# A change to a kernel

A Trainium2 kernel in Tile. Each change is traced through the code before it is run; then its result is given, and at the end why.

## The inputs

From the reference program:

~~~python
D_MODEL = 1024
BATCH = 1
SEQ = 128
DEPTH = 2
DEC_BATCH = 1
DEC_SEQ = 512
PAST_LEN = 256
GRID_W = 64
N_HEADS = 16
HEAD_DIM = D_MODEL // N_HEADS
ATTN_SCALE = HEAD_DIM ** -0.5
WIN_ROWS = 8
WIN_COLS = 16
Q_BLOCK = 128
D_LRU = D_MODEL
LRU_BLOCKS = 8
LRU_BLOCK_W = D_LRU // LRU_BLOCKS
CONV_W = 4
LRU_C = 8.0
D_FF = -(-(8 * D_MODEL) // (3 * 256)) * 256
N_MOD = 6
N_ATTN = (DEPTH + 1) // 2
N_LRU = DEPTH // 2
RMS_EPS = 1e-6
NEG_INF = -1e30
kernel_name = 'hybrid_na_rglru_flow_step'
_drawn_inputs = setup_inputs
def setup_inputs(seed: int = 0) -> dict:
    key = jax.random.key(seed)
    ks = jax.random.split(key, 32)
    f32 = jnp.float32
    def nrm(k, shape, scale):
        return jax.random.normal(k, shape, f32) * scale
    D = D_MODEL
    u = jax.random.uniform(ks[20], (N_LRU, 2, D_LRU), f32, 0.9, 0.999)
    a0 = u ** (1.0 / LRU_C)
    return {
        'x_prompt': nrm(ks[0], (BATCH, SEQ, D), 1.0),
        'x_sample': nrm(ks[1], (DEC_BATCH, DEC_SEQ, D), 1.0),
        'c': nrm(ks[2], (DEC_BATCH, D), 1.0),
        'cache_k': nrm(ks[3], (DEC_BATCH, N_ATTN, PAST_LEN, N_HEADS, HEAD_DIM), 1.0),
        'cache_v': nrm(ks[4], (DEC_BATCH, N_ATTN, PAST_LEN, N_HEADS, HEAD_DIM), 1.0),
        'state_h': nrm(ks[5], (DEC_BATCH, N_LRU, 2, D_LRU), 0.5),
        'c_ctx': nrm(ks[6], (D,), 1.0),
        'norm_g': 1.0 + nrm(ks[7], (DEPTH, 2, D), 0.02),
        'w_mod': nrm(ks[8], (DEPTH, D, N_MOD * D), 0.5 * D ** -0.5),
        'b_mod': nrm(ks[9], (DEPTH, N_MOD * D), 0.02),
        'attn_w_qkv': nrm(ks[10], (N_ATTN, D, 3 * D), D ** -0.5),
        'attn_w_o': nrm(ks[11], (N_ATTN, D, D), D ** -0.5),
        'attn_rpb': nrm(ks[12], (N_ATTN, N_HEADS, 2 * WIN_ROWS - 1, 2 * WIN_COLS - 1), 0.1),
        'lru_w_in': nrm(ks[13], (N_LRU, D, 2 * D_LRU), D ** -0.5),
        'lru_conv_w': nrm(ks[14], (N_LRU, CONV_W, D_LRU), CONV_W ** -0.5),
        'lru_conv_b': nrm(ks[15], (N_LRU, D_LRU), 0.02),
        'lru_w_a': nrm(ks[16], (N_LRU, 2, LRU_BLOCKS, LRU_BLOCK_W, LRU_BLOCK_W), LRU_BLOCK_W ** -0.5),
        'lru_b_a': nrm(ks[17], (N_LRU, 2, D_LRU), 0.02),
        'lru_w_i': nrm(ks[18], (N_LRU, 2, LRU_BLOCKS, LRU_BLOCK_W, LRU_BLOCK_W), LRU_BLOCK_W ** -0.5),
        'lru_b_i': nrm(ks[19], (N_LRU, 2, D_LRU), 0.02),
        'lru_lam': jnp.log(a0) - jnp.log1p(-a0),
        'lru_w_out': nrm(ks[21], (N_LRU, D_LRU, D), D_LRU ** -0.5),
        'ffn_w_gu': nrm(ks[22], (DEPTH, D, 2 * D_FF), D ** -0.5),
        'ffn_w_down': nrm(ks[23], (DEPTH, D_FF, D), D_FF ** -0.5),
        'final_g': 1.0 + nrm(ks[24], (D,), 0.02),
    }
def setup_inputs(seed=0):
    import zlib
    import numpy as np
    out = dict(_drawn_inputs(seed))
    spreads = {}
    factors = {'norm_g': 3.054,
     'attn_rpb': 8.0,
     'lru_b_a': 22.344,
     'lru_b_i': 7.759,
     'final_g': 7.905,
     'cache_k': 8.0,
     'cache_v': 8.0}
    for name, (base, spread) in spreads.items():
        noise = np.random.default_rng([zlib.crc32(name.encode()), seed]).standard_normal(out[name].shape)
        drawn = base * np.exp(spread * noise) if base else spread * noise
        out[name] = __import__('jax').numpy.asarray(drawn.astype(out[name].dtype))
    for name, factor in factors.items():
        out[name] = (out[name] * factor).astype(out[name].dtype)
    return out
~~~

## The kernel

This version passes the check below. Parts that the changes do not touch are left out, as marked.

~~~python
from contextlib import ExitStack, contextmanager, nullcontext
import numpy as np
import concourse.bass as bass
import concourse.tile as tile
from concourse import mybir
from concourse.masks import make_identity
F32 = mybir.dt.float32
F32R = mybir.dt.float32r
AF = mybir.ActivationFunctionType
ALU = mybir.AluOpType
AX = mybir.AxisListType
P = 128
D = 1024
KT = D // P
NLAT = 512
NTOK = 640
NT = NTOK // P
CH = ((0, 320), (320, 640))
# ... lines 19 to 22 left out
HD = 64
# ... lines 24 to 31 left out
ORDERED = (mybir.EngineType.PE, mybir.EngineType.DVE, mybir.EngineType.Activation)
# ... lines 33 to 37 left out
HT = NTOK // 2
HB = KH * HT
DEH = 5
# ... lines 41 to 45 left out
def _lay(inp):
# ... lines 47 to 71 left out
    def tiles(w):
# ... lines 73 to 82 left out
        "wqk": tiles(wq[:, :2 * D]),
        "wv": wq[:, 2 * D:].reshape(2, 4, P, 4, VW).transpose(3, 0, 2, 1, 4),
        "wo": tiles(g["attn_w_o"][0]),
# ... lines 86 to 105 left out
class _Step:
    def __init__(self, ctx, nc, tc, i, o):
        self.ctx, self.nc, self.tc, self.i, self.o = ctx, nc, tc, i, o
        self.main = ctx.enter_context(tc.tile_pool(name="main", bufs=1))
        self.psum = ctx.enter_context(tc.tile_pool(name="psg", bufs=3, space=bass.MemoryType.PSUM))
        self.n, self.ng, self.nu = 0, 0, 0
        self.anchor, self.pbufs, self.lastq, self.whole, self.nraw = None, {}, {}, False, 2
    def nm(self, s):
        self.n += 1
        return f"{s}_{self.n}"
    def t(self, shape, dt, tag, bufs=1, pool=None):
        return (pool or self.main).tile(shape, dt, tag=tag, name=self.nm(tag), bufs=bufs)
    def ps(self, tag=None):
        tag = tag if tag in self.ptags else self.ptags[0]
        return self.pp.tile([P, 512], F32, tag=tag, name=self.nm(tag), bufs=self.pbufs[tag])
    def pg(self, mx=True):
        self.ng += 1
        if mx and self.share and "mx" in self.pbufs and self.ng % 5 in (1, 3):
            return self.ps("mx")
        return self.psum.tile([P, 512], F32, tag="mm", name=self.nm("mm"), bufs=3)
    @contextmanager
    def phase(self, name, **tags):
        with self.tc.tile_pool(name="ps" + name, bufs=1, space=bass.MemoryType.PSUM, reuse_waits="tile") as self.pp, \
                self.tc.tile_pool(name=name, bufs=1, reuse_waits="tile") as self.sb:
# ... lines 130 to 133 left out
        self.ptags, self.pbufs, self.share = list(tags), tags, True
    def big(self, dt=F32R, n=NTOK):
        return self.t([P, KT, NTOK + 2], dt, "big", 4)[:, :, 0:n]
    def unit(self, src, slot=None):
        nc = self.nc
        if not isinstance(src, tuple):
            _, a, b = src.shape
            raw = self.t([P, a, b], F32, "raw", 3)
            nc.sync.dma_start(raw, src)
        else:
            a, b = KT, P
        if slot is None:
            self.nu += 1
            slot = "x" if self.wx and self.nu % 2 == 0 else "m"
        if slot == "x":
            hi = self.t([P, a, b], F32R, "whx", self.wx, self.sb)
            lo = self.t([P, a, b], F32R, "wlx", self.wx, self.sb)
        else:
            hi = self.t([P, a, b], F32R, "whi", 3)
            lo = self.t([P, a, b], F32R, "wlo", 3)
        if isinstance(src, tuple):
            d = self.kept[src].rearrange("p (h k m) -> p h k m", h=2, k=KT)
            for h, w in enumerate((hi, lo)):
                nc.sync.dma_start(w.bitcast(F32), d[:, h])
        else:
            self.split(hi, lo, raw)
        return hi, lo
    def keep(self, todo, n):
        nc = self.nc
        for _ in range(min(n, len(todo))):
# ... lines 164 to 175 left out
        raw = self.t([P, 2, n, P], F32, "raw", 3)
        nc.sync.dma_start(raw, src.rearrange("f p k m -> p f k m"))
        hi = self.t([P, 2, n, P], F32R, "whx" if x else "whi", 3, self.sb if x else None)
        lo = self.t([P, 2, n, P], F32R, "wlx" if x else "wlo", 3, self.sb if x else None)
        self.split(hi, lo, raw)
        return [(hi[:, j], lo[:, j]) for j in range(2)]
    def ws(self, w, xhi, xlo, evac, fill=1, ch=CH):
        u = self.unit(w)
        self.fill(fill)
        for t0, t1 in ch:
            ps = self.chunk(u, xhi, xlo, t0, t1)
            if t1 > NTOK:
                self.bias = self.t([P, 2], F32, "bias", 8)
                self.nc.scalar.copy(self.bias, ps[:, NTOK - t0:])
                t1 = NTOK
            evac(t0, slice(t0, t1), ps[:, 0:t1 - t0])
    def chunk(self, u, xhi, xlo, t0, t1, mx=True, ps=None):
        nc = self.nc
        hi, lo = u
        nk = hi.shape[1]
        ps = (self.pg(mx) if ps is None else ps)[:, :t1 - t0]
        s = slice(t0, t1)
        for k in range(nk):
            nc.tensor.matmul(ps, hi[:, k], xhi[:, k, s], start=(k == 0), stop=False)
            nc.tensor.matmul(ps, hi[:, k], xlo[:, k, s], start=False, stop=False)
            nc.tensor.matmul(ps, lo[:, k], xhi[:, k, s], start=False, stop=(k == nk - 1))
        return ps
    def part(self, ps, u, xhi, xlo, ks, t0, t1):
        nc, s = self.nc, slice(t0, t1)
        hi, lo = u
        for k in ks:
            nc.tensor.matmul(ps, hi[:, k], xhi[:, k, s], start=(k == 0), stop=False)
            nc.tensor.matmul(ps, hi[:, k], xlo[:, k, s], start=False, stop=False)
            nc.tensor.matmul(ps, lo[:, k], xhi[:, k, s], start=False, stop=(k == KT - 1))
    def ast(self, w, xhi, xlo, evac):
        nc = self.nc
        us = []
# ... lines 213 to 239 left out
        self.AB[l, nsub, 0] = A
        B = self.t([P, 2, KT], F32, f"B{l}{nsub}", 1)
        yield from self.mod_cols(l, j0, B)
        self.AB[l, nsub, 1] = B
    def mod_gate(self, l, j):
        G = self.t([P, 2, KT], F32, f"G{l}{j}", 1)
# ... lines 246 to 255 left out
    def fill(self, n):
        for _ in range(min(n, self.quota)):
            self.quota -= 1
            next(self.mods, None)
    def need(self, d, key):
        while key not in d:
            next(self.mods)
        return d[key]
# ... lines 264 to 270 left out
    def start(self, hi, lo, sp, big):
# ... lines 272 to 284 left out
        parts, us = {}, None
# ... lines 286 to 303 left out
            pm = {j: self.ps("sp") for j in (1, 0)}
# ... lines 305 to 311 left out
            pt = self.ps("tp")
# ... lines 313 to 335 left out
        acc = [[self.pg(), self.pg()], [self.pg(), self.ps("op")]]
# ... lines 337 to 347 left out
        for g in range(1, KT // NB + 1):
# ... lines 349 to 353 left out
            if us is None:
                us = []
                for raw in raws:
                    u = [self.t([P, KT, P], F32R, m, 3) for m in ("whi", "wlo")]
                    self.split(*u, raw)
                    us.append(u)
            for t in todo:
                products(t[0])
        return acc
    def moment(self, ssq, sp):
        nc = self.nc
        ps = self.ps("tp")
# ... lines 366 to 368 left out
        nc.vector.tensor_scalar(v, ps[:, 0:NT], 1.0 / D, EPS, ALU.mult, ALU.add)
        r = self.t([P, 8], F32, "rs", 2)[:, 0:NT]
        nc.gpsimd.tensor_tensor(r, v, self.mhalf.broadcast_to([P, NT]), ALU.pow)
        dg = self.t([P, NT, P], F32, "dg", 1, sp)
        self.rsb = self.t([P, NTOK], F32, "rsb", 1, sp)
        for s, a, b in _pieces(0, NTOK):
            j, m = a // P, (b - a) // P
            nc.vector.tensor_tensor(dg[:, j:j + m], self.ident.unsqueeze(1).broadcast_to([P, m, P]), r[:, j:j + m].unsqueeze(2).broadcast_to([P, m, P]), ALU.mult)
            ps = self.ps("sp" if s == 0 else "tp")
            for q in range(j, j + m):
                nc.tensor.matmul(ps[:, (q - j) * P:(q - j) * P + P], self.ones, dg[:, q], start=True, stop=True)
            nc.scalar.copy(self.rsb[:, a:b], ps[:, 0:b - a])
    def square(self, k, t0, t1):
        nc = self.nc
        s = slice(t0, t1)
# ... lines 384 to 390 left out
        if k < KT - 1 or self.whole:
            nc.vector.tensor_tensor(self.ssq[:, s], self.ssq[:, s], q, ALU.add)
        self.lastq[t0] = [q]
    def root(self, bl, parts, newton=False):
        nc, n = self.nc, len(bl)
        ps = self.ps()
        for i, (q, o) in enumerate(parts):
            for j, b in enumerate(bl):
# ... lines 399 to 401 left out
        self.var = nc.vector.tensor_scalar(v, ps[:, 0:n], 1.0 / D, EPS, ALU.mult, ALU.add).ins
        r = self.t([P, 8], F32, "rs", 2)[:, 0:n]
        if newton:
            y, z = [self.t([P, 8], F32, m, 1)[:, 0:n] for m in ("ry", "rz")]
            nc.scalar.activation(y, v, AF.Sqrt)
            nc.vector.reciprocal(y, y)
            nc.vector.tensor_tensor(z, v, y, ALU.mult)
            nc.vector.scalar_tensor_tensor(z, z, -0.5, y, ALU.mult, ALU.mult)
            nc.vector.scalar_tensor_tensor(r, z, 1.5, y, ALU.add, ALU.mult)
# ... lines 411 to 413 left out
    def diag(self, dg, r, n):
        self.dg = self.nc.vector.tensor_tensor(dg, self.ident.unsqueeze(1).broadcast_to([P, n, P]), r.unsqueeze(2).broadcast_to([P, n, P]), ALU.mult).ins
    def spread(self, dg, bl, ps, t0):
        for j, b in enumerate(bl):
            mm = self.nc.tensor.matmul(ps[:, b - t0:b - t0 + P], self.ones, dg[:, j], start=True, stop=True)
        return mm.ins
    def stat_root(self, t0, t1, newton=False):
# ... lines 421 to 423 left out
        t0, t1, bl, r = s
# ... lines 425 to 427 left out
    def stat_spread(self, s):
        t0, t1, bl, dg = s
        ps = self.ps("rr" if "rr" in self.ptags else "mx")
# ... lines 431 to 433 left out
    def stat(self, t0, t1, newton=False):
        return self.stat_spread(self.stat_diag(self.stat_root(t0, t1, newton)))
    def entry(self, hi, lo):
        self.u0, self.v0, self.p0 = self.unit(("wi", KT), "m"), self.unit(("wi", 0), "m"), self.pg(False)
        t0, t1 = CHB[0]
        ps = self.p0[:, 0:t1 - t0]
        with self.in_order(ORDERED[:1]):
            self.part(ps, self.u0, hi, lo, range(KT - 1), t0, t1)
            self.rs = self.root(range(0, NTOK, P), [(self.ssq, 0)])
            self.part(ps, self.u0, hi, lo, (KT - 1,), t0, t1)
    def scale(self, k, t0, t1, key, hi, lo):
        A = self.need(self.AB, key + (0,))
        for s, a, b in _pieces(t0, t1):
            c = A[:, s, k:k + 1]
            self.nc.scalar.activation(hi[:, k, a:b], self.x[:, k, a:b], AF.Copy, scale=c)
            self.nc.vector.scalar_tensor_tensor(lo[:, k, a:b], self.x[:, k, a:b], c, hi[:, k, a:b].bitcast(F32), ALU.mult, ALU.subtract)
    def shift(self, key, hi, lo):
        B = self.need(self.AB, key + (1,)).rearrange("p s k -> p k s")
        self.split(hi[:, :, NTOK:NTOK + 2], lo[:, :, NTOK:NTOK + 2], B)
    def stats(self):
        rt = self.t([P, NTOK], F32, "r", 1)
        for t0, t1 in CH[::-1]:
            self.stat(t0, t1)
            self.nc.scalar.copy(rt[:, t0:t1], self.r[0][:, 0:t1 - t0])
        self.rt = rt
    def residual(self, f, t0, t1, ps, G, sq):
        for s, a, b in _pieces(t0, t1):
            xs = self.x[:, f, a:b]
            last = self.nc.vector.scalar_tensor_tensor(xs, ps[:, a - t0:b - t0], G[:, s, f:f + 1], xs, ALU.mult, ALU.add).ins
        if sq:
            self.square(f, t0, t1)
        return last
# ... lines 466 to 475 stand in the diff
                done(f)
        if entry:
            self.shift(*nxt)
            self.entry(*nxt[1:])
        elif nxt:
            self.stats()
            self.shift(*nxt)
        self.whole = False
    def project_part(self, w, hi, lo, gk):
        G = self.need(self.gcols, gk)
        for f in range(0, KT, 2):
            for j, u in enumerate(self.two(w[f:f + 2], False)):
                for t0, t1 in CH:
                    self.residual(f + j, t0, t1, self.chunk(u, hi, lo, t0, t1, False), G, False)
    def project_last(self, w, hi, lo, gk):
        nc, tc = self.nc, self.tc
        G = self.need(self.gcols, gk)
        us = []
        for f in range(0, KT, 2):
            us += self.two(w[f:f + 2], f % 4)
        (a0, a1), (b0, b1) = CHL
        for f, u in enumerate(us):
            self.residual(f, a0, a1, self.chunk(u, hi, lo, a0, a1), G, True)
# ... lines 499 to 508 left out
        for f, u in enumerate(us):
            with tc.issue_after(mm) if f == KT - 1 else nullcontext():
                ps = self.chunk(u, hi, lo, b0, b1)
            last = self.residual(f, b0, b1, ps, G, False)
            xs = self.x[:, f, b0:b1]
            q = self.ssq[:, b0:b1] if f == 0 else self.t([P, HT], F32, "snap", 3, self.sb)[:, 0:b1 - b0]
            nc.scalar.activation(q, xs, AF.Square)
            if 0 < f < KT - 3:
                nc.gpsimd.tensor_tensor(self.ssq[:, b0:b1], self.ssq[:, b0:b1], q, ALU.add)
# ... lines 518 to 520 left out
                    final(f - 2)
        self.lastq[b0] = squares[KT - 3:]
        self.stat(b0, b1, True)
        r1 = self.r[0][:, 0:b1 - b0]
        with tc.issue_after(self.dg):
            for k in range(KT - 2, KT):
                final(k)
        for k in range(KT):
            xs = self.x[:, k, b0:b1]
            nc.vector.scalar_tensor_tensor(xs, xs, self.col("fg", k), r1, ALU.mult, ALU.mult)
        for k in (1, 3):
            store(k, a0, a1)
# ... lines 533 to 539 stand in the diff
        def cr(v):
            return v.rearrange("p (c r) -> p c r", r=ROWS)
        K = self.t([P, 960], F32, "K", 1, ap)
        def eq(t0, s, ps):
            if t0 == 0:
                nc.vector.tensor_scalar(Qr[:, 3, 8:16], cr(ps[:, 0:64]), 0.125, None, ALU.mult)
                for b in range(2):
                    nc.scalar.mul(Qr[:, b], cr(ps[:, 64 + b * P:192 + b * P]), 0.125)
            else:
                nc.scalar.mul(Qr[:, 2], cr(ps[:, 0:128]), 0.125)
                nc.vector.tensor_scalar(Qr[:, 3, 0:8], cr(ps[:, 128:192]), 0.125, None, ALU.mult)
                nc.scalar.mul(Q[:, NLAT:NTOK], ps[:, 192:320], 0.125)
        def ek(t0, s, ps):
            if t0 == 0:
                nc.scalar.copy(K[:, 0:320], ps)
                nc.vector.tensor_copy(K[:, 512:576], ps[:, 0:64])
# ... lines 556 to 583 stand in the diff
        def ev(tk, ps):
            nc.scalar.copy(V[:, tk, q * VW:q * VW + VW], ps)
        self.ast(self.i["wv"][q], hi, lo, ev)
    def keys(self, k, b):
        w = k[:, b * P:b * P + 256]
        return bass.AP(tensor=w.tensor, offset=w.offset, ap=[list(w.ap[0]), [576 - b * P, 2], [1, 256]])
    def softmax(self, p, b, QS, KS, KZ, bts, ap):
        nc = self.nc
        slot = (0, 1, 1, 2)[b]
        pts = []
        sps = [self.ps("sp") for a in range(2)]
        for a in range(2):
            q = QS[:, a, b * P:b * P + P]
            nc.tensor.matmul(sps[a], q, self.keys(KS[:, a], b), start=True, stop=False)
            nc.tensor.matmul(sps[a], q, self.keys(KZ[:, a], b), start=False, stop=True)
        for a in range(2):
            sp = sps[a]
            s = self.t([P, 512], F32, "S", 3, ap)
            nm = self.t([P, 1], F32, "nm", 3, ap)
            top = nc.vector.tensor_tensor_reduce(s.rearrange("p (a k) -> p a k", a=2), sp.rearrange("p (a k) -> p a k", a=2),
                                           bts[a][:, slot::3 - slot], -1.0, 3e38, ALU.add, ALU.min, accum_out=nm)
            sm = self.t([P, 1], F32, "sm", 3, ap)
            nc.scalar.activation(s, s, AF.Exp, scale=-1.0, bias=nm, accum_out=sm)
            rc = self.t([P, 1], F32, "rc", 3, ap)
            nc.vector.reciprocal(rc, sm)
            if a:
                nc.scalar.activation(s, s, AF.Copy, scale=rc)
            else:
                nc.vector.tensor_scalar(s, s, rc, None, ALU.mult)
            tp = self.ps()
            for j in range(4):
                nc.tensor.transpose(tp[:, j * P:j * P + P], s[:, j * P:j * P + P], self.ident)
            pt = self.t([P, 512], F32, "PT", 5, ap)
            nc.scalar.copy(pt, tp)
            pts.append(pt)
        self.anchor = top.ins
        self.fill(p > 0)
        return pts
    def softmax_prompt(self, QS, KS, KZ, ap):
        nc = self.nc
        mx = self.t([P, 2], F32, "mx", 2, ap)
        s = self.t([P, 2, P], F32, "S", 3, ap)
        sm = self.t([P, 2], F32, "sm2", 2, ap)
        sps = []
        for a in range(2):
            sp = self.ps("sp")
            q = QS[:, a, NLAT:NTOK]
            nc.tensor.matmul(sp[:, 0:P], q, KS[:, a, 832:960], start=True, stop=False)
            nc.tensor.matmul(sp[:, 0:P], q, KZ[:, a, 832:960], start=False, stop=True)
            nc.vector.tensor_reduce(mx[:, a:a + 1], sp[:, 0:P], AX.X, ALU.max)
            sps.append(sp)
        nc.vector.tensor_scalar(mx, mx, -1.0, None, ALU.mult)
        for a in range(2):
            nc.scalar.activation(s[:, a], sps[a][:, 0:P], AF.Exp, bias=mx[:, a:a + 1], accum_out=sm[:, a:a + 1])
        nc.vector.reciprocal(sm, sm)
        tp = self.ps()
        for a in range(2):
            nc.vector.tensor_scalar(s[:, a], s[:, a], sm[:, a:a + 1], None, ALU.mult)
            nc.tensor.transpose(tp[:, a * P:a * P + P], s[:, a], self.ident)
# ... lines 643 to 649 stand in the diff
        bts = []
        for a in range(2):
            h = 2 * p + a
            bt = self.t([P, 4, 256], F32, "bt", 2, ap)
            nc.gpsimd.memset(bt[:, 3], 0.0)
            for sl, e in ((0, "etoe"), (1, "emid"), (2, "etoe")):
                E = self.i[e]
                nc.sync.dma_start(bt[:, sl], bass.AP(tensor=E.tensor, offset=h * 3008, ap=[[8, 16], [376, 8], [1, 256]]))
            for e, sl in enumerate((0, 2)):
                bv = bt[:, sl].rearrange("p (c r) -> p c r", r=ROWS)
# ... lines 660 to 665 stand in the diff
            self.heads_out(p, b0, pts, ppt, V, cv, self.ps("op"), O)
    def heads_out(self, p, b0, pts, ppt, V, cv, op, O):
        nc = self.nc
        def parts():
            if b0:
                for a in (1, 0):
                    hp = slice(a * HD, a * HD + HD)
                    yield op[hp, 256:384], V[:, 4, p * P + a * HD:p * P + a * HD + HD], ppt[:, a * P:a * P + P], True, True
            for n in (1, 0):
                for j in range(4):
                    for a in (1, 0):
                        hp = slice(a * HD, a * HD + HD)
                        if j < 2:
                            v = V[:, (b0 + n + j) % 4, p * P + a * HD:p * P + a * HD + HD]
                        else:
                            v = cv[:, j - 2, hp]
                        yield op[hp, n * P:n * P + P], v, pts[n][a][:, j * P:j * P + P], j == 0, j == 3
        first = None
        for out, v, w, start, stop in parts():
# ... lines 685 to 690 stand in the diff
            for c0, c1, t0 in ((0, 16, 64 + b * P),) if b < 3 else ((0, 8, 448), (8, 16, 0)):
                ov = O[:, p, t0:t0 + (c1 - c0) * ROWS].rearrange("p (c r) -> p c r", r=ROWS)
# ... lines 693 to 698 stand in the diff
        todo = [("wi", KT), ("wi", 0)] + [("wi", f + g) for f in range(1, KT) for g in (KT, 0)] + [("wlo", f) for f in range(KT)]
        todo += [("gu", c * NF + f) for f in range(PLAIN) for c in range(2)] + [("gu", PLAIN)]
        for ci, n in enumerate((8, 7, 7)):
            hhi = self.big()
            hlo = self.big()
            sg = {}
            def eg(j):
                def ev(t0, s, ps):
                    if t0:
                        sg[j] = self.t([P, NTOK], F32, "sg", 2, fp)
                    g = sg[j]
                    nc.vector.tensor_tensor(g[:, s], ps, self.rt[:, s], ALU.mult)
                    for c, a, b in _pieces(s.start, s.stop):
                        nc.scalar.activation(g[:, a:b], g[:, a:b], AF.Silu, bias=self.bias[:, c:c + 1])
                return ev
            def eu(j):
                def ev(t0, s, ps):
                    u = self.t([P, 320], F32, "up", 2, fp)
                    nc.vector.tensor_tensor(u, ps, self.rt[:, s], ALU.mult)
                    for c, a, b in _pieces(s.start, s.stop):
                        g = sg[j][:, a:b]
                        nc.vector.scalar_tensor_tensor(g, u[:, a - t0:b - t0], self.bias[:, c:c + 1], g, ALU.add, ALU.mult)
                    self.mark = self.split(hhi[:, j, s], hlo[:, j, s], sg[j][:, s])
                return ev
            for j in range(n):
                f = f0 + j
                self.ws(self.i["gu"][l, f], hi, lo, eg(j), FG[0] * (f > 0), CHB)
                self.ws(self.i["gu"][l, NF + f], hi, lo, eu(j), FG[1] * (f > 0), CHB)
# ... lines 727 to 731 left out
            else:
                self.project(w, hhi, hlo, (l, 5), done=lambda f: self.fill(FG[2]))
            f0 += n
    def blocks(self, t, names):
        v = t.rearrange("p k t -> p (k t)")
        v = v[:, v.shape[1] - len(names) * HB:]
        for j, n in enumerate(names):
            self.X[n] = v[:, j * HB:j * HB + HB].rearrange("p (k t) -> p k t", k=KH)
    def opening(self, w, hi, lo, gk, key, xd, l):
        nc = self.nc
        G = self.need(self.gcols, gk)
        A, B = [self.need(self.AB, key + (j,)) for j in range(2)]
        us = [self.unit(w[f], "m" if f < KT - DEH else "x") for f in range(KT - 2)]
        self.load_x(xd)
        banks = [(f, c, (self.ps("mx") if c else self.pg(False))[:, 0:HT]) for f in range(KT - DEH) for c in range(2)]
# ... lines 747 to 749 left out
        def mm(f, c, ks=range(KT), ps=None):
            ps = self.pg()[:, 0:HT] if ps is None else ps
            self.part(ps, us[f], hi, lo, ks, *CH[c])
            return ps
        def res(f, c, ps):
            t0, t1 = CH[c]
            self.residual(f, t0, t1, ps, G, False)
            qs[f, c] = q = self.ssq[:, t0:t1] if f == 0 else self.t([P, HT], F32, "sq", 2, self.sb)
# ... lines 758 to 761 left out
        def add(f, c):
            t0, t1 = CH[c]
            if 0 < f < KT - 1:
                nc.vector.tensor_tensor(self.ssq[:, t0:t1], self.ssq[:, t0:t1], qs[f, c], ALU.add)
        def start(s):
            self.stat_spread(s)
            nc.scalar.copy(self.rt[:, s[0]:s[1]], self.r[0][:, 0:s[1] - s[0]])
        def halves(k, c):
            n = f"B{1 + k // KH}{1 + c}"
            return [self.X[n + p][:, k % KH] for p in "hl"]
        def gain(k, c):
            for s, a, b in _pieces(*CH[c]):
                v = self.x[:, k, a:b]
                nc.vector.scalar_tensor_tensor(v, v, A[:, s, k:k + 1], self.rt[:, a:b], ALU.mult, ALU.mult)
            for s, a, b in _pieces(*CH[c]):
                v = self.x[:, k, a:b]
                nc.scalar.activation(v, v, AF.Identity, bias=B[:, s, k:k + 1])
            nc.scalar.copy(halves(k, c)[0], self.x[:, k, slice(*CH[c])])
        def low(k, c):
            h, v = halves(k, c)
            nc.vector.tensor_tensor(v, self.x[:, k, slice(*CH[c])], h.bitcast(F32), ALU.subtract)
        def plain(u, c, ks=range(KT), ps=None):
            ps = self.pg(False)[:, 0:HT] if ps is None else ps
# ... lines 785 to 790 left out
        def gate(j, ps):
            hid[j] = self.t([P, HT], F32, "g", 3, self.sb)
            nc.scalar.activation(hid[j], ps, AF.Silu)
        def outs(j, c):
            return [t[:, j, c * HT:c * HT + HT] for t in (self.hhi, self.hlo)]
        def up(j, c, ps):
            nc.vector.tensor_tensor(hid[j], ps, hid[j], ALU.mult)
            nc.scalar.copy(outs(j, c)[0], hid[j])
        def rest(j, c):
            nc.vector.tensor_tensor(outs(j, c)[1], hid[j], outs(j, c)[0].bitcast(F32), ALU.subtract)
        def sums(k):
            b11, b12, b21, b22 = [self.x[:, j, a:a + HT] for j in (k, k + KH) for a in (0, HT)]
            t2 = self.t([P, HT], F32, "c22", 2, self.sb)
            tmp[k] = ("T1", b11), ("T2", t2), ("T3", b12), ("T4", b21)
            for n, v in zip(("T1", "T2", "T3", "T4"), ((b11, b12, b11), (t2, b22, b11), (b12, b22, b12), (b21, b21, t2))):
                nc.vector.tensor_tensor(*v, ALU.subtract)
                nc.scalar.copy(self.X[n + "h"][:, k], v[0])
        def lows(k):
            for n, v in tmp[k]:
                nc.vector.tensor_tensor(self.X[n + "l"][:, k], v, self.X[n + "h"][:, k].bitcast(F32), ALU.subtract)
# ... lines 811 to 813 left out
        self.blocks(self.t([P, 2 * KH, HT], F32R, "xt", 1, self.sb), ("T4h", "T4l"))
        with self.in_order():
            for ks in (range(KT - 2), (KT - 2,), (KT - 1,)):
                for f, c, ps in banks:
# ... lines 818 to 921 left out
        raw = self.t([P, KT, P], F32, "raw", 3)
        nc.sync.dma_start(raw, self.i["gu"][l, f])
        hi = self.t([P, KT, P], F32R, "whi", 3)
        lo = self.t([P, KT, P], F32R, "wlo", 3)
# ... lines 926 to 943 left out
        hi, lo = [self.t([P, KT, P], F32R, n, 3, self.sb) for n in ("whx", "wlx")]
# ... lines 945 to 954 left out
        hi, lo = [self.t([P, KH, P], F32R, n, 1, self.sb) for n in ("wuh", "wul")]
# ... lines 956 to 959 left out
        hi, lo = W
# ... lines 961 to 977 left out
        hi, lo = [t[:, j, c * HT:c * HT + HT] for t in (self.hhi, self.hlo)]
# ... lines 979 to 1005 left out
        self.wx, self.share = 0, False
# ... lines 1007 to 1033 left out
    def lru_prep(self, pool):
# ... lines 1035 to 1039 left out
        def sm(tag):
# ... lines 1041 to 1043 left out
        mx = sm("l_mx")
# ... lines 1045 to 1061 left out
        sp = sm("l_sp")
# ... lines 1063 to 1073 left out
    def lru(self, hi, lo, yhi, ylo, lp):
        nc = self.nc
        Z = [{} for _ in range(KT)]
        def tile(shape, tag, bufs):
            return self.t(shape, F32, tag, bufs, lp)
        def bias(ps, t0):
# ... lines 1080 to 1086 left out
            z["ps"] = self.chunk(z["u"], hi, lo, *CHB[0], ps=self.ps("mx")) if f else self.p0[:, 0:CHB[0][1] - CHB[0][0]]
# ... lines 1088 to 1093 left out
                z["pg"] = self.ps("mx")[:, 0:CHB[0][1] - CHB[0][0]]
# ... lines 1095 to 1126 left out
        def cv(f, z):
# ... lines 1128 to 1159 left out
        def sq(f, z):
            nc.scalar.activation(z["r"], z["r"], AF.Sqrt, scale=0.25)
        def ti(f, z):
            nc.vector.scalar_tensor_tensor(z["i"], z["i"], 1.0, z["xc"][:, None, :].broadcast_to([P, 2, LW]), ALU.add, ALU.mult)
        def s1(f, z):
            nc.vector.scalar_tensor_tensor(z["r"], z["a"], 1.0, z["r"], ALU.add, ALU.mult)
        def mu(f, z):
            nc.vector.tensor_tensor(z["i"], z["i"], z["r"], ALU.mult)
        def sc(f, z):
            for d in range(2):
                for sl, init in ((slice(0, NLAT), self.col(f"h{d}", f)), (slice(C0, LW), 0.0)):
                    hv, av = [t[:, d, sl] if d == 0 else t[:, d, sl][:, ::-1] for t in (z["i"], z["a"])]
                    nc.vector.tensor_tensor_scan(hv, av, hv, init, ALU.mult, ALU.add)
                e = LW - 1 if d == 0 else C0
                nc.gpsimd.tensor_copy(self.st[:, d * KT + f:d * KT + f + 1], z["i"][:, d, e:e + 1])
        def su(f, z):
            h = z["i"]
            z["y"] = y = z["a"][:, 0, 0:NTOK]
            fn, bn = [h[:, d, 0:NLAT].rearrange("p (r c) -> p c r", r=ROWS) for d in range(2)]
            for a0, a1, q0 in ((56, 64, 0), (0, 56, 64)):
                yv = y[:, q0:q0 + (a1 - a0) * ROWS].rearrange("p (c r) -> p c r", r=ROWS)
                nc.vector.tensor_tensor(yv, fn[:, a0:a1], bn[:, a0:a1], ALU.add)
            nc.vector.tensor_tensor(y[:, NLAT:NTOK], h[:, 0, C0:LW], h[:, 1, C0:LW], ALU.add)
        def ga(f, z):
            z["g"] = tile([P, NTOK], "gl", 3)
            if f > 1:
                z["v"] = self.unit(("wi", f), "x")
            if f:
                z["pg"] = self.chunk(z["v"], hi, lo, *CHB[0], False)
            else:
                z["v"] = self.v0
                self.part(z["pg"], z["v"], hi, lo, range(KH, KT), *CHB[0])
        def gb(f, z):
            z["ph"] = self.chunk(z["v"], hi, lo, *CHB[1], False)
        def bg(f, z):
            z["bg"] = bias(z["pg"], CHB[0][0])
        def ega(f, z):
            nc.vector.tensor_tensor(z["g"][:, 320:640], z["pg"][:, 0:320], self.rt[:, 320:640], ALU.mult)
        def egb(f, z):
            nc.vector.tensor_tensor(z["g"][:, 0:320], z["ph"][:, 0:320], self.rt[:, 0:320], ALU.mult)
        def ge(f, z):
            for c, a, b in _pieces(0, NTOK):
                nc.scalar.activation(z["g"][:, a:b], z["g"][:, a:b], AF.Gelu_apprx_tanh, bias=z["bg"][:, c:c + 1])
        def yg(f, z):
            nc.vector.tensor_tensor(z["y"], z["y"], z["g"], ALU.mult)
        def hs(f, z):
            nc.scalar.copy(yhi[:, f], z["y"])
        def ls(f, z):
            nc.vector.tensor_tensor(ylo[:, f], z["y"], yhi[:, f].bitcast(F32), ALU.subtract)
        g, h, e, d = [[fn(n) for n in range(k)] for fn, k in ((gates, 4), (tanhs, 4), (exps, 2), (halves, 2))]
        order = ((g[0], 0), (h[0], 0), (g[1], 0), (h[1], 0), (cl, 0), (e[0], 0), (e[1], 0), (g[2], 0), (xa, 1), (whole, 1), (g[3], 0), (d[0], 0),
                 (h[2], 0), (sc, -1), (su, -1), (e1, 1), (xb, 1), (pad, 1), (h[3], 0), (d[1], 0), (yg, -1), (e2, 1), (egb, 0), (c1, 1),
                 (sq, 0), (ti, 0), (hs, -1), (ga, 1), (cv, 1), (s1, 0), (bg, 1), (ls, -1), (gb, 1), (ega, 1), (ge, 0), (mu, 0))
        for t in range(-1, KT + 1):
            for step, lag in order:
                if 0 <= t + lag < KT:
                    step(t + lag, Z[t + lag])
    def split(self, hi, lo, v):
        self.nc.scalar.copy(hi, v)
        return self.nc.vector.tensor_tensor(lo, v, hi.bitcast(F32), ALU.subtract).ins
    @contextmanager
    def in_order(self, engines=ORDERED):
        code = self.nc.cur_bb.bb.instructions
        n = len(code)
        yield
        last = {}
        for ins in list(code)[n:]:
            if ins.engine in engines:
                if ins.engine in last:
                    self.tc.add_manual_dep(ins, last[ins.engine], mybir.DependencyInfo(mybir.DependencyClass.NoSync, mybir.DependencyReason.DATA), reason="in_order")
                last[ins.engine] = ins.name
# ... lines 1231 to 1236 left out
    def run(self):
# ... lines 1238 to 1240 left out
        self.ident = self.t([P, P], F32, "ident", 1)
        make_identity(nc, self.ident)
# ... lines 1243 to 1255 left out
        self.AB, self.gcols = {}, {}
        wbig = self.big(F32, NTOK + 2)
        xhi = self.big()
        xlo = self.big()
        with ExitStack() as banks:
            self.pp = banks.enter_context(tc.tile_pool(name="psattn", bufs=1, space=bass.MemoryType.PSUM))
            self.begin(dict(tp=2, sp=2, op=1, quota=24))
            with tc.tile_pool(name="start", bufs=1) as sp:
                ccr = self.t([2 * KT, P], F32, "ccr", 1, sp)
                nc.sync.dma_start(ccr, i["cc"])
                pc = self.ps("tp")
                nc.tensor.transpose(pc[:, :2 * KT], ccr, self.ident[:2 * KT, :2 * KT])
                nc.scalar.activation(self.cs, pc[:, :2 * KT], AF.Silu)
                self.x = self.big(F32)
                acc = self.start(xhi, xlo, sp, wbig)
            self.mods = self.modulations()
            V = self.big(F32, NTOK + 2)
            V = V.rearrange("p k t -> p (k t)")[:, 0:NT * D].rearrange("p (t d) -> p t d", t=NT)
            O = self.big(F32)
            self.sb = ap = banks.enter_context(tc.tile_pool(name="attn", bufs=1, reuse_waits="tile"))
            self.kz = self.t([P, 2, 960], F32R, "KZ", 1, ap)
            for a in range(2):
                nc.gpsimd.memset(self.kz[HD - a * HD:P - a * HD, a].bitcast(F32), 0.0)
            QK = self.qk(0, xhi, xlo, ap, acc)
# ... lines 1280 to 1301 stand in the diff
        self.nraw = 3
        self.new_x(xpool)
        self.load_x(i["x"])
        xd = dram.tile([D, NTOK], F32, tag="xd", name="xd")
        with self.phase("ffn0", at=2, rr=1, mx=2, wx=2, quota=56) as fp:
            self.project(i["wo"], ohi, olo, (0, 2), ((0, 1), xhi, xlo), None, True)
            def last(w, hhi, hlo, gk):
                self.nh, self.nl = self.big(n=NTOK + 2), self.big(n=NTOK + 2)
                self.project(w, hhi, hlo, gk, ((1, 0), self.nh, self.nl),
                             lambda f: nc.sync.dma_start(xd[f * P:f * P + P], self.x[:, f]), entry=True)
            self.ffn(0, xhi, xlo, fp, last)
        xpool.close()
        mpool.close()
        xhi, xlo = self.nh, self.nl
        yhi = self.big()
        ylo = self.big()
        with self.phase("lru", mx=1, wx=3) as lp:
            with self.in_order():
                self.lru(xhi, xlo, yhi, ylo, lp)
            nc.gpsimd.dma_start(o["nh"], self.st)
        x1, x2 = self.big(n=NTOK + 2), self.big(n=NTOK + 2)
        self.new_x(self.ctx)
        with self.phase("ffn1", at=1, mx=3, mc=1, wx=3) as fp:
            self.X = {}
# ... lines 1326 to 1332 left out
def kernel(**inputs):
# ... lines 1334 to 1337 left out
    ins = {k: nc.dram_tensor(f"in_{k}", v.shape, F32, kind="ExternalInput").ap() for k, v in arrays.items()}
# ... lines 1339 to 1343 left out
~~~

## The check

Each version is built for the chip and then run in the instruction-level simulator with its race detector on. The run must end, and the outputs must be finite and agree with the reference within bounds. A version can fail by a data race, a semaphore race, a deadlock, NaN or inf, wrong values, a read of memory that it has not written, or a refusal by the build. The simulator fills memory that was never written with NaN and refuses most reads of bytes that still belong to an earlier tile. Tile gives a tile its slot at its first write; tiles of one tag take their slots in the order in which the code first writes them, while other ready work may be reordered; a deadlock over slots is found when the kernel is built.

## Change 1, to the kernel above

~~~diff
--- before.py
+++ after.py
@@ -466,10 +466,17 @@
     def project(self, w, hi, lo, gk, nxt=None, done=None, ahead=False, entry=False):
         G = self.need(self.gcols, gk)
         self.whole = entry
+        us, early = self.early if ahead else ([], [])
+        early = {(f, c): ps for f, c, ps in early}
         for f in range(KT):
-            u = self.unit(w[f], "m" if ahead else "mx"[f % 2] if entry else None)
-            for t0, t1 in CH:
-                self.residual(f, t0, t1, self.chunk(u, hi, lo, t0, t1, not ahead or f > 1), G, nxt)
+            u = us[f] if f < len(us) else self.unit(w[f], "m" if ahead else "mx"[f % 2] if entry else None)
+            for c, (t0, t1) in enumerate(CH):
+                ps = early.pop((f, c), None)
+                if ps is None:
+                    ps = self.chunk(u, hi, lo, t0, t1, not ahead or f > 1)
+                else:
+                    self.part(ps, u, hi, lo, (KT - 1,), t0, t1)
+                self.residual(f, t0, t1, ps, G, nxt)
                 if nxt:
                     self.scale(f, t0, t1, *nxt)
             if done:
@@ -533,7 +540,7 @@
         for t0, t1, ks in ((b0, b1, (1,)), (a0, a1, (5, 7)), (b0, b1, (3, 5, 7))):
             for k in ks:
                 store(k, t0, t1)
-    def qk(self, p, hi, lo, ap, acc=None):
+    def qk(self, p, hi, lo, ap, acc=None, late=False):
         nc = self.nc
         Q = self.t([P, NTOK], F32, "r", 1)
         Qr = Q[:, 0:NLAT].rearrange("p (b c r) -> p b c r", b=4, r=ROWS)[:, :, ::-1]
@@ -556,28 +563,36 @@
             else:
                 nc.scalar.copy(K[:, 320:512], ps[:, 0:192])
                 nc.vector.tensor_copy(K[:, 832:960], ps[:, 192:320])
-        if acc:
-            for ev, banks in zip((eq, ek), acc):
-                for (t0, t1), ps in zip(CH, banks):
-                    ev(t0, slice(t0, t1), ps[:, 0:t1 - t0])
-        else:
-            self.ws(self.i["wqk"][p], hi, lo, eq, 0)
-            self.ws(self.i["wqk"][KT + p], hi, lo, ek, 0)
-        nc.sync.dma_start(K[:, 576:832], self.i["ck"][p * P:p * P + P])
-        nc.sync.dma_start(self.o["nk"][p * P:p * P + P], K[:, 832:960])
         QS = self.t([P, 2, NTOK], F32R, "QS", 2, ap)
         KS = self.t([P, 2, 960], F32R, "KS", 2, ap)
         KZ = self.kz
-        for S, v, lo in ((QS, Q, [Q, Q]), (KS, K, [KZ[:, 0], KZ[:, 1]])):
+        def stack(S, v, lo, n):
             for a in range(2):
                 hp = slice(a * HD, a * HD + HD)
                 nc.scalar.copy(S[hp, a], v[hp])
                 nc.vector.tensor_tensor(lo[a][hp], v[hp], S[hp, a].bitcast(F32), ALU.subtract)
-        for S, lo in ((QS, Q), (KS, None)):
             for a in range(2):
                 hp = slice(a * HD, a * HD + HD)
                 op = slice(HD - a * HD, P - a * HD)
-                nc.sync.dma_start(S[op, a].bitcast(F32), (lo[hp] if lo is not None else S[hp, a].bitcast(F32)))
+                nc.sync.dma_start(S[op, a].bitcast(F32), (v[hp] if n else S[hp, a].bitcast(F32)))
+        def keyed(banks):
+            for (t0, t1), ps in zip(CH, banks):
+                ek(t0, slice(t0, t1), ps[:, 0:t1 - t0])
+            nc.sync.dma_start(K[:, 576:832], self.i["ck"][p * P:p * P + P])
+            nc.sync.dma_start(self.o["nk"][p * P:p * P + P], K[:, 832:960])
+            stack(KS, K, [KZ[:, 0], KZ[:, 1]], 0)
+        if acc:
+            for (t0, t1), ps in zip(CH, acc[0]):
+                eq(t0, slice(t0, t1), ps[:, 0:t1 - t0])
+            banks = acc[1]
+        else:
+            self.ws(self.i["wqk"][p], hi, lo, eq, 0)
+            u = self.unit(self.i["wqk"][KT + p])
+            banks = [self.chunk(u, hi, lo, *c) for c in CH]
+        stack(QS, Q, [Q, Q], 1)
+        if late:
+            return QS, KS, KZ, lambda: keyed(banks)
+        keyed(banks)
         return QS, KS, KZ
     def vq(self, q, hi, lo, V):
         nc = self.nc
@@ -643,7 +658,7 @@
         pt = self.t([P, 256], F32, "PT", 5, ap)
         nc.scalar.copy(pt, tp[:, 0:256])
         return pt
-    def attend(self, p, QS, KS, KZ, V, O, ap):
+    def tables(self, p, ap):
         nc = self.nc
         cv = self.t([P, 2, P], F32, "cv", 2, ap)
         nc.sync.dma_start(cv, self.i["cv"][p])
@@ -660,6 +675,9 @@
                 mv = self.mask[:, 32 * e:32 * e + 32].unsqueeze(2).broadcast_to([P, 32, ROWS])
                 nc.gpsimd.tensor_tensor(bv, bv, mv, ALU.add)
             bts.append(bt)
+        return cv, bts
+    def attend(self, p, QS, KS, KZ, V, O, ap):
+        cv, bts = self.tables(p, ap)
         for b0 in (0, 2):
             pts = [self.softmax(p, b, QS, KS, KZ, bts, ap) for b in (b0, b0 + 1)]
             ppt = self.softmax_prompt(QS, KS, KZ, ap) if b0 else None
@@ -685,6 +703,9 @@
             with self.tc.issue_after(first) if first is not None else nullcontext():
                 mm = nc.tensor.matmul(out, v, w, start=start, stop=stop)
             first = first if first is not None else mm.ins
+        self.heads_back(p, b0, op, O)
+    def heads_back(self, p, b0, op, O):
+        nc = self.nc
         for n in range(2):
             b = b0 + n
             orv = op[:, n * P:n * P + P].rearrange("p (c r) -> p c r", r=ROWS)[:, ::-1]
@@ -693,6 +714,121 @@
                 nc.vector.tensor_copy(ov, orv[:, c0:c1])
         if b0:
             nc.vector.tensor_copy(O[:, p, 512:640], op[:, 256:384])
+    def attend_last(self, p, QS, KS, KZ, keyed, V, O, ap, w):
+        nc = self.nc
+        cv, bts = self.tables(p, ap)
+        ohi, olo = self.big(), self.big()
+        us = [self.unit(w[f], "m") for f in range(2)]
+        early = [(f, c, self.pg(False)[:, 0:HT]) for f, c in ((0, 0), (0, 1), (1, 0))]
+        tiles = [(b, a) for b in range(2) for a in range(2)] + [None] + [(b, a) for b in (2, 3) for a in range(2)]
+        Z = [{} for _ in tiles]
+        pts = {}
+        def high(k):
+            nc.scalar.copy(ohi[:, k], O[:, k])
+        def low(k):
+            nc.vector.tensor_tensor(olo[:, k], O[:, k], ohi[:, k].bitcast(F32), ALU.subtract)
+        def fill(js, k):
+            for j in js:
+                f, c, ps = early[j]
+                self.part(ps, us[f], ohi, olo, (k,), *CH[c])
+        def scores(i):
+            z, t = Z[i], tiles[i]
+            if t:
+                b, a = t
+                q = QS[:, a, b * P:b * P + P]
+                z["sp"] = sp = self.ps("sp")
+                nc.tensor.matmul(sp, q, self.keys(KS[:, a], b), start=True, stop=False)
+                nc.tensor.matmul(sp, q, self.keys(KZ[:, a], b), start=False, stop=True)
+            else:
+                z["sp"] = [self.ps("sp")[:, 0:P] for _ in range(2)]
+                for a, sp in enumerate(z["sp"]):
+                    q = QS[:, a, NLAT:NTOK]
+                    nc.tensor.matmul(sp, q, KS[:, a, 832:960], start=True, stop=False)
+                    nc.tensor.matmul(sp, q, KZ[:, a, 832:960], start=False, stop=True)
+        def peak(i):
+            z, t = Z[i], tiles[i]
+            if t:
+                slot = (0, 1, 1, 2)[t[0]]
+                z["s"] = s = self.t([P, 512], F32, "S", 3, ap)
+                z["nm"] = self.t([P, 1], F32, "nm", 3, ap)
+                nc.vector.tensor_tensor_reduce(s.rearrange("p (a k) -> p a k", a=2), z["sp"].rearrange("p (a k) -> p a k", a=2),
+                                               bts[t[1]][:, slot::3 - slot], -1.0, 3e38, ALU.add, ALU.min, accum_out=z["nm"])
+            else:
+                z["nm"] = mx = self.t([P, 2], F32, "mx", 2, ap)
+                for a in range(2):
+                    nc.vector.tensor_reduce(mx[:, a:a + 1], z["sp"][a], AX.X, ALU.max)
+                nc.vector.tensor_scalar(mx, mx, -1.0, None, ALU.mult)
+        def power(i):
+            z = Z[i]
+            if tiles[i]:
+                z["sm"] = self.t([P, 1], F32, "sm", 3, ap)
+                nc.scalar.activation(z["s"], z["s"], AF.Exp, scale=-1.0, bias=z["nm"], accum_out=z["sm"])
+            else:
+                z["s"] = self.t([P, 2, P], F32, "S", 3, ap)
+                z["sm"] = self.t([P, 2], F32, "sm2", 2, ap)
+                for a in range(2):
+                    nc.scalar.activation(z["s"][:, a], z["sp"][a], AF.Exp, bias=z["nm"][:, a:a + 1], accum_out=z["sm"][:, a:a + 1])
+        def share(i):
+            z, s = Z[i], Z[i]["s"]
+            rc = self.t([P, 2], F32, "rc2", 2, ap)[:, 0:z["sm"].shape[1]]
+            nc.vector.reciprocal(rc, z["sm"])
+            if tiles[i]:
+                nc.vector.tensor_scalar(s, s, rc, None, ALU.mult)
+            else:
+                for a in range(2):
+                    nc.vector.tensor_scalar(s[:, a], s[:, a], rc[:, a:a + 1], None, ALU.mult)
+        def turn(i):
+            z = Z[i]
+            z["tp"] = tp = self.ps()
+            s = z["s"] if tiles[i] else z["s"].rearrange("p a k -> p (a k)")
+            for j in range(4 if tiles[i] else 2):
+                nc.tensor.transpose(tp[:, j * P:j * P + P], s[:, j * P:j * P + P], self.ident)
+        def back(i):
+            n = 512 if tiles[i] else 256
+            pts[i] = self.t([P, 512], F32, "PT", 5, ap)[:, 0:n]
+            nc.scalar.copy(pts[i], Z[i]["tp"][:, 0:n])
+        N = len(tiles)
+        free = [(j, k) for k in range(KT - 1) for j in range(2)]
+        with self.in_order():
+            keyed()
+            for k in range(3):
+                high(k)
+                low(k)
+            fill((0, 1), 0)
+            fill((0, 1), 1)
+            scores(0)
+            high(3)
+            scores(1)
+            high(4)
+            fill((0, 1), 2)
+            for i in range(N + 2):
+                if i < N:
+                    peak(i)
+                    power(i)
+                if i + 2 < N:
+                    scores(i + 2)
+                if i < 4:
+                    low(3 + i)
+                    if i < 2:
+                        high(5 + i)
+                if 1 <= i <= N:
+                    share(i - 1)
+                if i < 4:
+                    fill((0, 1), 3 + i)
+                if i == 6:
+                    self.heads_out(p, 0, [[pts[0], pts[1]], [pts[2], pts[3]]], None, V, cv, self.ps("op"), O)
+                if 1 <= i <= N:
+                    turn(i - 1)
+                    back(i - 1)
+            fill((2,), 0)
+            fill((2,), 1)
+            self.heads_out(p, 2, [[pts[5], pts[6]], [pts[7], pts[8]]], pts[4], V, cv, self.ps("op"), O)
+            high(KT - 1)
+            low(KT - 1)
+            for k in range(2, KT - 1):
+                fill((2,), k)
+        self.early = us, early
+        return ohi, olo
     def ffn(self, l, hi, lo, fp, last):
         nc = self.nc
         f0 = 0
@@ -1280,22 +1416,16 @@
             self.vq(0, xhi, xlo, V)
             nc.sync.dma_start(self.csb, bass.AP(tensor=i["cc"].tensor, offset=0, ap=[[0, P], [1, 2 * D]]))
             nc.scalar.activation(self.csb, self.csb, AF.Silu)
-            for p in range(8):
+            for p in range(7):
                 if p == 3:
                     self.lru_prep(ap)
                 self.attend(p, *QK, V, O, ap)
-                if p < 7:
-                    QK = self.qk(p + 1, xhi, xlo, ap)
-                    if p % 2 == 1:
-                        self.vq((p + 1) // 2, xhi, xlo, V)
-                if p == 6:
-                    self.anchor = None
-                    self.need(self.AB, (0, 1, 1))
-                    ohi = self.big()
-                    olo = self.big()
-                    for k in range(KT - 1):
-                        self.split(ohi[:, k], olo[:, k], O[:, k])
-            self.split(ohi[:, KT - 1], olo[:, KT - 1], O[:, KT - 1])
+                QK = self.qk(p + 1, xhi, xlo, ap, late=p == 6)
+                if p % 2 == 1:
+                    self.vq((p + 1) // 2, xhi, xlo, V)
+            self.anchor = None
+            self.need(self.AB, (0, 1, 1))
+            ohi, olo = self.attend_last(7, *QK, V, O, ap, i["wo"])
             nc.sync.dma_start(o["nv"], V[:, 4])
         xhi = self.big(n=NTOK + 2)
         xlo = self.big(n=NTOK + 2)
~~~

### Trace

1. The hunks, in order.
 - `project`: with `ahead`, takes `self.early` (weights `us` and open PSUM banks), finishes them with `part(... (KT - 1,) ...)`, and otherwise calls `chunk`.
 - `qk`: gains `late`. Q and K stacking are regrouped in `stack`, and the K half can be returned as the closure `keyed`, holding two "mm" banks.
 - `attend`: split into `tables` ("cv", "bt") and the rest.
 - `heads_out`: its copies move to `heads_back`.
 - `attend_last`: new. It touches "big" (two tiles), "whi"/"wlo" (two units), "mm" (three banks), "sp", "tp", "op", "S", "nm", "sm", "mx", "sm2", "rc2" and "PT", all inside `in_order()`.
 - `run`: loops over p = 0..6, then calls `attend_last(7, ...)`.

2. `project` with `ahead`. The early entries are (0,0), (0,1) and (1,0). Does each bank get k = 0..7 exactly once? Banks 0 and 1 get `fill((0, 1), 0)`, then 1, then 2, then `3 + i` for i = 0..3, so 0..6. Bank 2 gets 0, 1, then `range(2, KT - 1)`, so 0..6. The missing k = 7 comes from `self.part(ps, u, hi, lo, (KT - 1,), t0, t1)`. `start=(k == 0)` opens each group once, and each group has its own bank, so no `first_mm` clears another group's bits. The sums are complete.

3. Pair (1,1) uses `chunk` with `not ahead or f > 1` false, so it takes an "mm" bank. The bank of (0,0) is free once its residual has read it. The residual needs `G` for (0,2). Whether the generator has already yielded it by `self.need(self.AB, (0, 1, 1))` lies in left-out lines. It is not guessed at.

4. `qk(7, late=True)`. The banks of the K projection stay full until `keyed()`. `self.need(...)` runs between; any "mm" tile it takes has one slot of three to turn over. In `attend_last` the first write of an early bank is `fill((0, 1), 0)`, after `keyed()` in code order, and `ek`'s reads come before it on ACT and DVE. `ek`'s inputs come from matmuls issued before the block, so these waits point backwards and the slots come free.

5. Stacking. In `stack(QS, Q, [Q, Q], 1)` the low part overwrites Q, then `v[hp]` is sent by DMA: the low part, as before. For K, n = 0 sends the high part, as before. The K cache DMA into `K[:, 576:832]` still precedes the copy. Values are unchanged.

6. "big", bufs 4. After wbig, xhi, xlo and x come V and O. Then ohi and olo need the old xhi and xlo, last read by the K chunk of p = 7 and by `vq(3)` at p = 5. Both come before the block, so nothing waits on a later instruction there.

7. `high`/`low`/`fill` order. `high` of 0..2, 3 and 4 is issued before the loop, 5 at i = 0 and 6 at i = 1; `low(3 + i)` comes before `fill((0, 1), 3 + i)`. Each k is written before it is read. `high(7)` follows the second `heads_out`, which writes `O[:, 7]`.

8. The "sp" banks. `self.begin(dict(tp=2, sp=2, op=1, quota=24))` gives two. `tiles` has nine entries: 0..3 with one bank each, index 4 = `None` with two banks (`[self.ps("sp")[:, 0:P] for _ in range(2)]`), and 5..8 with one each. The hand run:
 - Before the loop: scores(0) and scores(1) fill both slots.
 - i = 0: peak(0) frees one and scores(2) takes it.
 - i = 1: peak(1) frees one and scores(3) takes it. Held: tiles 2 and 3.
 - i = 2: peak(2) frees one. scores(4) needs two: the first bank takes it, the second must wait for peak(3), which stands at i = 3.

9. Is that wait at i = 2 circular? PE stands at the second bank of scores(4). DVE must reach peak(3), passing `low(5)` (high(5) was at i = 0) and share(1) (power(1) was at i = 1). peak(3) needs the score of tile 3, made on PE at i = 1, and an "S" slot out of 3. That slot is tile 0's, freed by turn(0) on PE at i = 1. Nothing there lies behind scores(4) on PE, so DVE gets through and the second bank is granted. This one closes.

10. i = 3. The code order is peak(3), power(3), scores(5), low(6), share(2), fill, turn(2), back(2). Both "sp" banks now belong to tile 4. They are read by peak(4)'s `tensor_reduce` and also by power(4): `nc.scalar.activation(z["s"][:, a], z["sp"][a], AF.Exp, ...)`. Power(4) is issued at i = 4. So scores(5) on PE needs power(4) on ACT.

11. Can ACT reach power(4) while PE stands at scores(5)? `in_order()` defaults to `ORDERED`, PE, DVE and Activation, and chains each instruction of an engine to the preceding one in code order. On ACT, power(4) at i = 4 comes after back(2) at i = 3, `nc.scalar.copy(pts[i], Z[i]["tp"][:, 0:n])`. Back(2) reads the transposes of turn(2). On PE, turn(2) comes after scores(5). The ring is: scores(5) → slot held until power(4) → behind back(2) → data from turn(2) → behind scores(5).

12. Could another bank break it? A third "sp" slot does not exist: 3 "mm" + 2 + 2 + 1 = 8 banks, all of PSUM. Could the order be relaxed? The NoSync edges fix it on both engines. The old `softmax_prompt` took the same two banks, but ran outside such an ordered block, and its exponentials preceded any later "sp" write in the code. The new pipeline places scores(5) ahead of them.

13. The rest in brief. `rc2` slices to width 1 or 2, matching `sm`. "S" keeps 512 fp32 per partition in either shape. "PT" with 5 slots would hold pts 0..4 before `heads_out` at i = 6, with back(5) after it. No further finding is needed.

14. Weighing. The ring in steps 10 and 11 is certain on every schedule, because it rests on two banks, fixed engine orders and a real data dependence. It stands in front of every numeric result and should surface when slots are assigned at build. The forecast is a deadlock over the "sp" slots.

Verdict before the run: it deadlocks (chance of passing: 4 in 100).

### Result

The version deadlocked.

~~~text
DeadlockException: Deadlock detected!
Tile whi_893_4309 (needed by I-4311, InstTensorCopy from kernel.py::1354) is waiting for a slot of tag 'whi' of pool 'main' (bufs=3); all of that tag's slots are held by whi_804_3842, whi_807_3848, whi_886_4238.
Tile raw_913_4520 (needed by I-4521, InstDMACopy from kernel.py::142) is waiting for a slot of tag 'raw' of pool 'main' (bufs=3); all of that tag's slots are held by raw_892_4307, raw_899_4378, raw_906_4449.
Tile big_878_4158 (needed by I-4697, InstTensorCopy from kernel.py::1354) is waiting for a slot of tag 'big' of pool 'main' (bufs=4); all of that tag's slots are held by big_801_3838, big_802_3839, big_81_474, big_82_475.
Tile sp_836_3974 (needed by I-3975, InstMatmult from kernel.py::740) is waiting for a slot of tag 'sp' of pool 'psattn' (bufs=2); all of that tag's slots are held by sp_828_3946, sp_829_3947.
If the tiles on a line above must be live at the same time, raise bufs= for their tag or give some of them another tag.
  line 1470, in kernel: with tile.TileContext(nc, schedule_with_timeline_sim=True) as tc:
~~~

## Trying a fix

Steps 10 and 11 found it: sp_836_3974 is the bank of scores(5), while sp_828_3946 and sp_829_3947 are tile 4's pair. The whi, raw and big lines are later work. Moving scores(i + 2) behind back(i - 1) cuts the ring without another PSUM bank.

~~~diff
--- before.py
+++ after.py
@@ -806,6 +806,4 @@
                     peak(i)
                     power(i)
-                if i + 2 < N:
-                    scores(i + 2)
                 if i < 4:
                     low(3 + i)
@@ -821,4 +819,6 @@
                     turn(i - 1)
                     back(i - 1)
+                if i + 2 < N:
+                    scores(i + 2)
             fill((2,), 0)
             fill((2,), 1)
~~~

turn(2) now precedes scores(5), so back(2) and then power(4) can finish while PE waits for a bank. The second bank of scores(4) still needs only peak(3), and S and PT keep their counts. Still open is whether left-out modulation code asks for a fourth mm bank while the early banks are open, or whether a wrong value was hidden. The ring itself closes, so a pass is likely. Chance of passing: 84 in 100.

The patched version passed the check.

The run confirms that the moved request breaks the ring, which is what "The ring itself closes" meant, and that neither the early "mm" banks nor a wrong value fails the check; it was not run on a chip. The patch cures the fault. It gives up issuing scores(i + 2) ahead of turn(i - 1) on PE in each turn that has both, though only scores(5) closed the ring; a move for that entry alone was the narrower place. "The whi, raw and big lines are later work" rests partly on left-out lines and is only likely.

## Why change 1 failed

The rule is that a request for a slot must not stand, in any engine's fixed order, ahead of work that the last reader of that slot needs. It comes from the code, the `in_order()` edges and the two "sp" slots, and the message agrees.

Before the change `softmax_prompt` also took two "sp" banks, but outside any `in_order()` block, with its exponentials coded before any later "sp" write.

On a chip. The build stops while the instructions are being ordered, so no program exists and nothing reaches a chip.

The trace in hindsight. Steps 8, 10 and 11 decided it and hold. Step 9 holds too: the second prompt bank was granted. One detail of step 1 is false: not everything it lists lies inside `in_order()`. The two calls `self.unit(w[f], "m")`, which write "whi" and "wlo", stand before the block. The ring does not rest on that detail.

One detail of step 13 is false as well. The prompt's "S" tile is `[P, 2, P]`, which is 256 fp32 per partition and not 512; it fits, because a slot is sized to the largest tile of its tag.

Step 3 rested on left-out lines for when the (0, 2) gate is ready, and step 4 on unseen tags used by `self.need`. The failure left step 3 untested. The patched version keeps those lines and passes, so neither fails the check.

To carry over. When a software pipeline with fixed engine order requests a slot that is still held, check that the last reader of that slot does not stand behind the request, through any chain of engine orders and data dependences. An entry that takes more slots than its neighbours, such as one with two slots of a two-slot tag, needs this check on its own.
